# A change to a kernel

A Trainium2 kernel in Tile. Each change is traced through the code before it is run; then its result is given, and at the end why.

## The inputs

From the reference program:

~~~python
D_MODEL = 1024
BATCH = 1
SEQ = 2048
DEPTH = 1
HEAD_DIM = 64
HEADS_PER_GROUP = 8
DILATION_GROUPS = ((128, 1), (512, 4), (2048, 16))
N_GROUPS = len(DILATION_GROUPS)
ATTN_QKV_WIDTH = N_GROUPS * HEADS_PER_GROUP * HEAD_DIM
ATTN_OUT_WIDTH = HEADS_PER_GROUP * HEAD_DIM
BAND_BLOCK = 128
ROPE_THETA = 10000.0
LRU_WIDTH = 1024
LRU_BLOCKS = 16
LRU_BLOCK_WIDTH = LRU_WIDTH // LRU_BLOCKS
CONV_WIDTH = 4
LRU_C = 8.0
N_BRANCHES = 2
SPLIT_SIZES = (ATTN_QKV_WIDTH, ATTN_QKV_WIDTH, ATTN_QKV_WIDTH, ATTN_OUT_WIDTH,
               LRU_WIDTH, LRU_WIDTH, N_BRANCHES * D_MODEL)
IN_WIDTH = sum(SPLIT_SIZES)
SPLIT_POINTS = [int(v) for v in np.cumsum(SPLIT_SIZES)[:-1]]
DEEPNORM_ALPHA = (2.0 * DEPTH) ** 0.25
DEEPNORM_BETA = (8.0 * DEPTH) ** -0.25
LN_EPS = 1e-5
NEG_INF = -1e30
kernel_name = "hybrid_dilated_attn_rglru_deepnorm"
~~~

The reference program's inputs, by name, type and shape:

~~~text
x: float32 [1, 2048, 1024]
w_in: float32 [1, 1024, 9216]
b_in: float32 [1, 9216]
conv_w: float32 [1, 4, 1024]
conv_b: float32 [1, 1024]
lru_wr: float32 [1, 16, 64, 64]
lru_br: float32 [1, 1024]
lru_wi: float32 [1, 16, 64, 64]
lru_bi: float32 [1, 1024]
lru_lambda: float32 [1, 1024]
w_attn_proj: float32 [1, 512, 1024]
w_lru_proj: float32 [1, 1024, 1024]
w_out: float32 [1, 1024, 1024]
b_out: float32 [1, 1024]
ln_gain: float32 [1, 1024]
ln_bias: float32 [1, 1024]
~~~

## The kernel

This version passes the check below. Parts that the changes do not touch are left out, as marked.

~~~python
from contextlib import ExitStack
import concourse.bass as bass
import concourse.tile as tile
from concourse import mybir
from concourse.masks import make_identity
from concourse._compat import with_exitstack
F32 = mybir.dt.float32
F32R = mybir.dt.float32r
AF = mybir.ActivationFunctionType
ALU = mybir.AluOpType
PSUM = bass.MemoryType.PSUM
DRAM = bass.MemoryType.DRAM
P = 128
S = 2048
D = 1024
KT = 8
NCH = 4
CH = 512
HP = 4
NEG = 1e30
ALPHA = 2.0 ** 0.25
EPS = 1e-5
FT_Q, FT_K, FT_V = 0, 12, 24
FT_GA, FT_U, FT_GL, FT_MA, FT_MB = 36, 40, 48, 56, 64
@with_exitstack
def hybrid_block_kernel(ctx: ExitStack, tc: tile.TileContext, a: dict, out: bass.AP):
    nc = tc.nc
    sp, act, dve, pool, pe = nc.sync, nc.scalar, nc.vector, nc.gpsimd, nc.tensor
    def flat(t):
        return t.bitcast(F32)
    dram = ctx.enter_context(tc.tile_pool(name="dram", bufs=1, space=DRAM))
    ga_scr = dram.tile([4 * P, S], F32, name="ga_scr")
    o_scr = [[dram.tile([S, 132], F32, name=f"o_scr{g}{hp}") for hp in range(HP)] for g in range(3)]
    at_scr = dram.tile([4 * P, S], F32, name="at_scr")
    hb_scr = dram.tile([D, S], F32, name="hb_scr")
    mg_scr = dram.tile([2 * D, S], F32, name="mg_scr")
    yb_scr = dram.tile([D, S], F32, name="yb_scr")
    v_scr = [[dram.tile([S, 260], F32, name=f"v_scr{g}{j}") for j in range(2)] for g in range(3)]
    qk_scr = {(n, u): dram.tile([P, S], F32, name=f"{n}_scr{u}") for u in range(12) for n in ("qh", "ql", "k")}
    wl_scr = [dram.tile([P, 7, CH], F32, name=f"wl_scr{p}") for p in range(36)]
    u_scr = [dram.tile([P, CH], F32, name=f"u_scr{i}") for i in range(8)]
    cst = ctx.enter_context(tc.tile_pool(name="cst", bufs=1))
    ident = cst.tile([P, P], F32, name="ident")
    make_identity(nc, ident)
    mask = cst.tile([P, 256], F32, name="mask")
# ... lines 46 to 50 left out
    b72 = cst.tile([P, 72], F32, name="b72")
    pool.dma_start(b72[:, FT_V:], a["b_in"][:, FT_V:])
    pool.dma_start(b72[:, 0:FT_V], a["b_in"].rearrange("(h d) f -> d h f", h=2)[:, :, 0:FT_V])
    bh = cst.tile([P, 72], F32, name="bh")
    bn = cst.tile([P, 72], F32, name="bn")
    lr = cst.tile([P, 8, 8], F32, name="lr")
    pool.dma_start(lr, a["lru_vec"])
    brh = cst.tile([P, 2, 8], F32, name="brh")
    sp2 = cst.tile([P, 8], F32, name="sp2")
    def softplus():
        lam = lr[:, 7, :]
        t = [cst.tile([P, 8], F32, name=f"spt{i}") for i in range(4)]
# ... lines 63 to 76 left out
    X = ctx.enter_context(tc.tile_pool(name="X", bufs=1))
    def big(slot, shape, dt, name):
        return (Y if slot[0] == "Y" else Z if slot[0] == "Z" else X).tile(shape, dt, name=name, tag=slot)
    now = {"n": 0}
    late, pe_late = [], []
    def later(lag, fn):
        late.append((now["n"] + lag, fn))
    def pe_later(lag, fn):
        pe_late.append((now["n"] + lag, fn))
    def run(queue):
        due = [x for x in queue if x[0] <= now["n"]]
        queue[:] = [x for x in queue if x[0] > now["n"]]
        for _, fn in due:
            fn()
    E = mybir.EngineType
    ctx.enter_context(tc.manual_schedule(engines={E.PE, E.Activation, E.DVE, E.Pool, E.SP}))
    UNIT = {1: "A11", 2: "A12", 3: "S4", 4: "A22", 5: "S1", 6: "S2", 7: "S3"}
    BLK = {1: "B11", 2: "B21", 3: "B22", 4: "T4", 5: "T1", 6: "T2", 7: "T3"}
    XSLOT = {"B11": "X2", "B21": "X3", "T2": "X4", "T3": "X5", "T1": "X1", "T4": "X0", "B12": "X0", "B22": "XA"}
    PLAIN = [(fi, k, c) for c in range(2) for k in range(2) for fi in range(2)]
    MID, EDGE = (1, 6, 7, 5, 2, 4, 3), (1, 2, 6, 7, 4, 5, 3)
    stA = ctx.enter_context(ExitStack())
    sl_p = stA.enter_context(tc.tile_pool(name="sl_p", bufs=1))
    ps = stA.enter_context(tc.tile_pool(name="ps", bufs=2, space=PSUM))
    NS, NL = 32, 4
    TRACE = False
    vacant = list(range(NS))
    home = {}
    def take(name, dt=F32R):
        if not vacant:
            raise RuntimeError(f"no slot at {now['n']}: {[x[1].name if hasattr(x[1],'name') else x[1] for x in home.values()]} chains {len(chains)}")
        i = vacant.pop(0)
        t = sl_p.tile([P, CH], dt, tag=f"s{i}", name=name)
        home[id(t)] = (i, t)
        return t
    def give(*ts):
        for t in ts:
            vacant.append(home.pop(id(t))[0])
    def give_sent(*ts):
        for t in ts:
            later(2, lambda t=t: give(t))
    lo_vacant = list(range(NL))
    def take_lo(name):
        i = lo_vacant.pop(0)
        return i, sl_p.tile([P, 2, CH], F32R, tag=f"lo{i}", name=name)
    half_t = cst.tile([P, 1], F32, name="half_t")
    dve.memset(half_t, 0.5)
    one_t = cst.tile([P, 1], F32, name="one_t")
    dve.memset(one_t, 1.0)
    LEN = 2.75
    chains = []
    left = {}
    class Ask:
        def __init__(self, lag=1, need=0, keep=3, cond=None, **eng):
            self.lag, self.need, self.cond, self.eng = lag, need and need + keep, cond, eng
    def spend(**eng):
        for k, v in eng.items():
            left[k] = left.get(k, 0.0) - v
    def start_chain(gen, rank=0):
        chains.append([now["n"], next(gen), gen, now["n"] + rank])
        chains.sort(key=lambda ch: ch[3])
    def run_chains():
        for ch in list(chains):
            while True:
                t, ask, gen, rank = ch
                if now["n"] < t + ask.lag or len(vacant) < ask.need:
                    break
                if ask.cond and not ask.cond():
                    break
                if any(left[e] <= 0 for e in ask.eng):
                    break
                spend(**ask.eng)
                try:
                    ch[:] = [now["n"], next(gen), gen, rank]
                except StopIteration:
                    chains.remove(ch)
                    break
    XB = {}
    xr = {}
    def new_block(n):
        XB[n] = big(XSLOT[n], [P, 4, 2, CH], F32R, f"x{n}") if XSLOT[n] != "XA" else \
            sl_p.tile([P, 4, 2, CH], F32R, tag="XA", name=f"x{n}")
    def hi_lo(n, kk, src, eng=dve):
        t = XB[n][:, kk]
        act.activation(t[:, 0], src, AF.Copy)
        eng.tensor_tensor(out=t[:, 1], in0=src, in1=flat(t[:, 0]), op=ALU.subtract)
    def load_raw(b, c, kk, eng=sp):
        kx = kk + (4 if b[1] == "2" else 0)
        r = xr[b, kk] = take(f"x{b}{c}{kk}", F32)
        eng.dma_start(r, a["xT"][:, kx, c * CH:(c + 1) * CH])
    def drop_raw(b, kk):
        give(xr.pop((b, kk)))
    def tt(eng, out, in0, in1, op):
        eng.tensor_tensor(out=out, in0=in0, in1=in1, op=op)
    U, LO, raw = {}, {}, {}
    def load_w(s, n, eng=sp):
        r = raw[s, n] = take(f"w{n}_{s}", F32)
        eng.dma_start(r.rearrange("p (k f) -> p k f", f=P), w_part(s, "A21" if n[0] == "S" else n))
    def w_part(s, n):
        f = plan[s][1][int(n[1]) - 1][0]
        k = 4 * (int(n[2]) - 1)
        return a["w_in"][f, :, k:k + 4, :]
    def added(s, n, x):
        t = raw[s, n].rearrange("p (k f) -> p k f", f=P)
        pool.dma_start(t, w_part(s, x), accum_op=ALU.add)
    def sums(s):
        def add(n, x, y):
            t = raw[s, n] = take(f"{n}_{s}", F32)
            tt(dve, t, raw[s, x], raw[s, y], ALU.add)
        if plan[s][0]:
            add("S1", "S3", "A22")
        add("S2", "S1", "A11")
        add("S4", "S2", "A12")
        if plan[s][0]:
            tt(dve, raw[s, "S3"], raw[s, "S3"], raw[s, "A11"], ALU.add)
            spend(DVE=2.6)
        else:
            spend(DVE=1.8)
    def by_head(t, mixed=True):
        return t.rearrange("p (k d h) -> p k h d" if mixed else "p (k h d) -> p k h d", h=2, d=64)
    def prep_w(s, j):
        n = units_of(s)[j]
        r = raw.pop((s, n))
        h = take(f"h{n}_{s}")
        heads = by_head if plan[s][4] == "qk" else (lambda t, mixed=True: t)
        act.activation(heads(h), heads(r, False), AF.Copy)
        spend(ACT=.66)
        if (s, j // 2) not in LO:
            LO[s, j // 2] = take_lo(f"l{j}_{s}")
        l = LO[s, j // 2][1][:, j % 2]
        if plan[s][2] is None or not plan[s][0]:
            eng = pool if j % 2 == 0 and plan[s][2] else dve
            tt(eng, heads(l), heads(r, False), heads(flat(h)), ALU.subtract)
            if eng is pool:
                spend(POOL=1.55)
            else:
                spend(DVE=.93)
        give(r)
        U[s, n] = (h, l)
        if plan[s][2] and not plan[s][0] and (j % 2 or j == 6):
            jj = j - j % 2
            t = LO[s, j // 2][1][:, 0:j - jj + 1]
            later(2, lambda: sp.dma_start(wl_scr[plan[s][3]][:, jj:j + 1], flat(t)))
    def load_lo(s, j):
        t = LO[s, j // 2] = take_lo(f"l{j}_{s}")
        n = 1 if j == 6 else 2
        sp.dma_start(flat(t[1][:, 0:n]), wl_scr[plan[s][3]][:, j:j + n])
    def units_of(s):
        return ("A11", "A21", "A12", "A22") if plan[s][2] is None else [UNIT[p] for p in plan[s][2]]
    lo_, up_ = slice(0, 64), slice(64, P)
    CS = {}
    def blocks(t, g):
        return t.rearrange("p (r j) -> p j r", r=4 if g == 1 else 16)
# ... lines 230 to 258 left out
        hi = take("hi" + nm)
        act.activation(hi, flat(rp), AF.Copy, scale=0.125)
        dve.scalar_tensor_tensor(out=rp, in0=flat(rp), scalar=0.125, in1=flat(hi), op0=ALU.mult, op1=ALU.subtract)
        yield Ask()
        for t, part in ((hi, "qh"), (rp, "ql")):
# ... lines 264 to 270 left out
    vs_free = [sl_p.tile([P, 4, 130], F32, name=f"vs{j}") for j in range(2)]
# ... lines 272 to 275 left out
    def v_chain(vt, sgn, f, c):
        g, hp = divmod(f - FT_V, 4)
        st = {}
        def turn():
            tp = st["tp"] = ps.tile([P, 4, P], F32, tag="t", name=f"vtp{f}_{c}", bufs=2)
            for b in range(4):
                pe.transpose(tp[:, b, :], flat(vt)[:, b * P:(b + 1) * P], ident)
            give(vt)
# ... lines 284 to 294 left out
    def store_chain(t, dst):
        yield Ask()
        sp.dma_start(dst, t)
        give_sent(t)
    def mg_chain(y, sgn, f, c, bank=None):
        i = f - FT_MA
        if bank is None:
            yield Ask(lag=0, ACT=.66)
        act.activation(y, y if bank is None else bank, AF.Tanh, scale=0.5 * sgn, bias=bh[:, f:f + 1])
        if now["n"] >= base[NQ - 1]:
            act.dma_start(mg_scr[i * P:(i + 1) * P, c * CH:(c + 1) * CH], y)
            give(y)
            return
        yield Ask()
        sp.dma_start(mg_scr[i * P:(i + 1) * P, c * CH:(c + 1) * CH], y)
        give_sent(y)
# ... lines 311 to 313 left out
        act.activation(t, y, AF.Tanh, scale=0.5 * sgn, bias=bh[:, f:f + 1])
        act.activation(y, y, AF.Identity, scale=0.5 * sgn, bias=bh[:, f:f + 1])
# ... lines 316 to 332 left out
    lrn = cst.tile([P, 4, 8], F32, name="lrn")
    ubs = sl_p.tile([P, 8, 5, 5], F32, name="ubs")
    hst = sl_p.tile([P, 8, 2], F32, name="hst")
    dve.memset(ubs, 0.0)
    dve.memset(hst, 0.0)
    ub_free = [sl_p.tile([P, CH + 4], F32, name=f"ub{j}") for j in range(3)]
    GLG, GW = {}, {}
# ... lines 340 to 342 left out
    def lru(i, c, ub):
# ... lines 344 to 383 left out
        def gates():
            for j in range(2):
                g = ps.tile([P, CH], F32, tag="g", name=f"g{j}{nm}", bufs=2)
                pe.matmul(g, gw[:, 0, j], vh, start=True, stop=False)
                pe.matmul(g, gw[:, 0, j], vl, start=False, stop=False)
                pe.matmul(g, gw[:, 1, j], vh, start=False, stop=True)
                pg.append(g)
            give(vh, vl)
            if c in ((0, 3) if i in put_off else (1, 3)):
                give(GW[i])
# ... lines 394 to 400 left out
        act.activation(e, tr, AF.Exp, scale=sp2n[:, i:i + 1], bias=sp2n[:, i:i + 1])
        act.activation(e, e, AF.Identity, scale=0.5, bias=half_t)
        act.activation(tr, tr, AF.Tanh, scale=sp2[:, i:i + 1], bias=sp2[:, i:i + 1])
# ... lines 404 to 413 left out
        act.activation(tr, tr, AF.Identity, bias=one_t)
# ... lines 415 to 423 left out
        give(tr, s)
        if c == 1 and i in put_off:
            yield Ask(lag=0, need=1, keep=3)
            g = GLG[i, 1] = take("glg" + nm, F32)
# ... lines 428 to 430 left out
        g = GLG.pop((i, c))
        tt(pool, g, g, h, ALU.mult)
        give(h)
        yield Ask()
# ... lines 435 to 446 left out
    for h in range(2):
        for p, (kind, f0, f1) in enumerate(seq):
            plan.append((h, ((f0, kind), (f1, kind)), None if p < 2 else EDGE if p == len(seq) - 1 else MID, p, kind))
    NQ = len(plan)
    ticks = [8 if pl[2] is None else 7 for pl in plan]
    base = [sum(ticks[:s]) for s in range(NQ + 1)]
    def total(dst, bank, u, f, sgn, bias):
        if bias:
            b = (b72 if sgn > 0 else bn)[:, f:f + 1]
            dve.scalar_tensor_tensor(out=dst, in0=bank, scalar=b, in1=u, op0=ALU.add, op1=ALU.add)
        else:
            tt(dve, dst, bank, u, ALU.add)
    def result(s, fi, c, bank, u):
        kind = plan[s][4]
        f = plan[s][1][fi][0]
        sgn = -1.0 if fi else 1.0
        nm = f"{f}_{c}"
        if u is None:
            y = take("y" + nm, F32)
            spend(ACT=.7)
            start_chain(mg_chain(y, 1.0, f, c, bank))
            return
        if kind in ("qk", "v"):
            y = take("y" + nm)
            total(flat(y), bank, u, f, sgn, True)
            start_chain(qk_chain(y, f, c) if kind == "qk" else v_chain(y, sgn, f, c))
        elif kind == "mg":
            y = take("y" + nm, F32)
            total(y, bank, u, f, sgn, False)
            start_chain(mg_chain(y, sgn, f, c))
        elif kind == "ga" or not fi:
            y = take("y" + nm, F32)
            total(y, bank, u, f, sgn, False)
            start_chain(silu_chain(y, sgn, f, c))
        else:
            i = f - FT_U
            if c == 1 and i in put_off:
                y = take("y" + nm, F32)
                total(y, bank, u, f, sgn, True)
                act.activation(ubs[:, i, 2, 0:3], y[:, CH - 3:CH], AF.Copy)
                start_chain(store_chain(y, u_scr[i]))
                return
            ub = ub_free.pop(0)
            total(ub[:, 3:3 + CH], bank, u, f, sgn, True)
            start_chain(lru(i, c, ub), 7 if c % 2 else 0)
    def product(s, j):
        order = plan[s][2]
        if order is None:
            fi, k, c = PLAIN[j]
            n, x, first, last, end = f"A{fi + 1}{k + 1}", XB[f"B{k + 1}{c + 1}"], k == 0, k == 1, c == 1
        else:
            n, x, first, last, end = UNIT[order[j]], XB[BLK[order[j]]], True, True, True
        if first:
            Q["b"] = ps.tile([P, CH], F32, tag="q", name=f"q{j}_{s}", bufs=4)
            if order is None:
                Q["b", fi] = Q["b"]
        bank = Q["b"] if order else Q["b", fi]
        h, l = U[s, n]
        i = 0
        for kk in range(4):
            ks = slice(kk * P, (kk + 1) * P)
            for w, xx in ((h, 0), (h, 1), (l, 0)):
                pe.matmul(bank, w[:, ks], x[:, kk, xx], start=(first and i == 0), stop=(last and i == 11))
                i += 1
            if i == 6:
                run(pe_late)
        if end:
# ... lines 514 to 516 left out
            if u % 2 or u == 6:
                lo_vacant.append(LO.pop((s, u // 2))[0])
    def evacuate(s, j):
        half, _, order, _, _ = plan[s]
        b = Q["b"]
        c0, c1 = 2 * half, 2 * half + 1
        if order is None:
            fi, k, c = PLAIN[j]
            if k:
                result(s, fi, c0 + c, Q["b", fi], None)
            return
        pid = order[j]
        if pid == 1:
            Q["e"] = take(f"e{s}", F32)
            act.activation(Q["e"], b, AF.Copy)
        elif pid == 2:
            result(s, 0, c0, b, Q["e"])
        elif pid == 6:
            Q["u2"] = take(f"u{s}", F32)
            tt(dve, Q["u2"], Q["e"], b, ALU.subtract)
        elif pid == 7:
            Q["u3"] = take(f"v{s}", F32)
            tt(dve, Q["u3"], Q["u2"], b, ALU.add)
        elif pid == 5:
            result(s, 1, c1, b, Q["u3"])
            tt(dve, Q["u2"], Q["u2"], b, ALU.add)
        elif pid == 4:
            result(s, 1, c0, b, Q["u3"])
        else:
            result(s, 0, c1, b, Q["u2"])
        last = {"e": (2, 6), "u2": (3,), "u3": (4, 5)}
        for n, p in last.items():
            if pid in p and all(order.index(x) <= j for x in p):
                give(Q.pop(n))
    Q = {}
    COST = {1: dict(ACT=.66), 2: dict(DVE=.72), 6: dict(DVE=.72), 7: dict(DVE=.72), 5: dict(DVE=1.45), 4: dict(DVE=.72), 3: dict(DVE=.72)}
    events = {}
    def at(t, fn):
        events.setdefault(t, []).append(fn)
    for s in range(1, NQ):
        t0 = base[s] - (3 if plan[s][0] else 4)
        if plan[s][2] is None:
            for d, n in ((4, "A11"), (4, "A21"), (3, "A12"), (3, "A22")):
                at(t0 - d, lambda s=s, n=n: load_w(s, n))
            for j in range(4):
                at(t0 + j, lambda s=s, j=j: prep_w(s, j))
            continue
        if plan[s][0]:
            for d, n in ((5, "A11"), (5, "S3"), (4, "A22"), (4, "A12")):
                at(t0 - d, lambda s=s, n=n: load_w(s, n))
        else:
            for d, n in ((6, "S1"), (6, "S3"), (4, "A11"), (3, "A22"), (3, "A12")):
                at(t0 - d, lambda s=s, n=n: load_w(s, n))
            at(t0 - 4, lambda s=s: added(s, "S1", "A22"))
            at(t0 - 4, lambda s=s: added(s, "S3", "A11"))
        at(t0 - 1, lambda s=s: sums(s))
        for j in range(7):
            if plan[s][0] and j % 2 == 0:
                at(t0 + j - 1, lambda s=s, j=j: load_lo(s, j))
            at(t0 + j, lambda s=s, j=j: prep_w(s, j))
    for s, pl in enumerate(plan):
        if pl[0] and pl[4] == "ug":
            i = pl[1][1][0] - FT_U
            if i not in put_off:
                continue
            at(base[s] - 12, lambda i=i: start_chain(lru(i, 1, None)))
    def one_block(b, kk):
        if kk == 0:
            new_block(b)
        hi_lo(b, kk, xr[b, kk])
        spend(ACT=.6, DVE=.65)
    def block_sums(n):
        for kk in K4:
            r11, r12, r21, r22 = (xr[b, kk] for b in ("B11", "B12", "B21", "B22"))
            if n == "T1":
                tt(dve, r11, r11, r12, ALU.subtract)
            elif n == "T3":
                tt(dve, r12, r22, r12, ALU.subtract)
            elif n == "T2":
                tt(dve, r22, r11, r22, ALU.add)
            else:
                tt(dve, r21, r22, r21, ALU.subtract)
        spend(DVE=2.5)
    SUM_IN = {"T1": "B11", "T3": "B12", "T2": "B22", "T4": "B21"}
    def sum_block(n):
        new_block(n)
        for kk in K4:
            hi_lo(n, kk, xr[SUM_IN[n], kk])
        spend(ACT=2.2, DVE=2.5)
    def drop_block(n):
        for kk in K4:
            drop_raw(SUM_IN[n], kk)
    K4 = range(4)
    def sum_events(t):
        for d, fn, n in ((0, block_sums, "T1"), (1, block_sums, "T3"), (2, block_sums, "T2"), (3, block_sums, "T4"),
                         (4, sum_block, "T2"), (5, sum_block, "T3"), (6, sum_block, "T1")):
            at(t + d, lambda fn=fn, n=n: fn(n))
    E0 = base[len(seq)] - 7
    for d, b, c in ((2, "B11", 2), (4, "B21", 2), (7, "B12", 3), (9, "B22", 3)):
# ... lines 616 to 621 left out
    def drop_cs():
        for t in CS[0] + CS[1]:
            give(t)
    def load_cs(half):
        for k in range(2):
            c = 2 * half + k
            CS[k] = (take(f"cos{c}", F32), take(f"sin{c}", F32))
            for x in range(2):
                for t, n in zip(CS[k], ("cos", "sin")):
                    sp.dma_start(t[64 * x:64 * x + 64], a[n].rearrange("(h x i) s -> x i h s", h=2, x=2)[x][:, :, c * CH:(c + 1) * CH])
    at(12, lambda: load_cs(0))
    at(base[len(seq)] - 10, drop_cs)
    at(base[len(seq)] + 12, lambda: load_cs(1))
    USLOT = (("X4", "X3", "X2"), ("Y0", "X1", "X0"))
    VSLOT = {(0, 0): "X5", (2, 0): "Y1", (1, 0): "Y2", (0, 1): "X5", (2, 1): "Y1", (1, 1): "Y2"}
    zero = [False, False]
    B2 = {}
    units = {}
    def unit(u):
        return (0, 2, 1)[u % 3], u // 3
    def unit_parts(u):
        sl = USLOT[u % 2]
        g, hp = unit(u)
        q = {(n, h): qk_scr[n, 4 * g + hp].rearrange("(d h) s -> h d s", h=2)[h] for n in ("qh", "ql", "k") for h in range(2)}
        def k_part(h, hs, os):
            def fn():
                if h == 0:
                    units[u] = [None, big(sl[1], [P, 2, S], F32R, f"B{u}")]
                    if u < 2:
                        B2[u] = big(sl[2], [P, 2, S], F32R, f"C{u}")
                        pool.memset(flat(B2[u][up_, 0]), 0.0)
                        pool.memset(flat(B2[u][lo_, 1]), 0.0)
                    units[u].append(B2[u % 2])
                _, B1, b2 = units[u]
                sp.dma_start(flat(b2[hs, h]), q["k", h])
                def split(t):
                    if (u, h) == (0, 0):
                        act.activation(B1[hs, h, t], flat(b2[hs, h, t]), AF.Copy)
                        act.activation(B1[os, h, t], flat(B1[hs, h, t]), AF.Copy)
                        eng = dve
                    else:
                        pool.tensor_copy(B1[hs, h, t], flat(b2[hs, h, t]))
                        pool.tensor_copy(B1[os, h, t], flat(B1[hs, h, t]))
                        eng = pool
                    eng.tensor_tensor(out=b2[hs, h, t], in0=flat(b2[hs, h, t]), in1=flat(B1[hs, h, t]), op=ALU.subtract)
                later(3, lambda: split(slice(0, S // 2)))
                later(4, lambda: split(slice(S // 2, S)))
            return fn
        def q_part(hs, h, n):
            def fn():
                if (hs, h) == (lo_, 0):
                    units[u][0] = big(sl[0], [P, 2, S], F32R, f"A{u}")
                sp.dma_start(flat(units[u][0][hs, h]), q[n, h])
            return fn
        return [k_part(0, lo_, up_), k_part(1, up_, lo_), q_part(lo_, 0, "qh"), q_part(up_, 0, "ql"),
                q_part(lo_, 1, "ql"), q_part(up_, 1, "qh")]
    VT = {}
    def v_parts(g, j):
        src = v_scr[g][j]
        def part(i):
            def fn():
                if i == 0:
                    VT[g, j] = big(VSLOT[g, j], [P, 16, 260], F32, f"V{g}{j}")
                V = VT[g, j]
                if g == 0:
                    sp.dma_start(V[:, 4 * i:4 * i + 4], src[i * CH:(i + 1) * CH].rearrange("(n p) f -> p n f", p=P))
                elif g == 1:
                    sp.dma_start(V[:, 4 * i:4 * i + 4], src[i * CH:(i + 1) * CH].rearrange("(j r) f -> j r f", r=4))
                else:
                    sp.dma_start(V[:, 4 * i:4 * i + 4], src.rearrange("(i r) f -> i r f", r=16)[:, 4 * i:4 * i + 4])
            return fn
        return [part(i) for i in range(4)]
    def biases():
        dve.tensor_scalar(out=bh, in0=b72, scalar1=0.5, scalar2=None, op0=ALU.mult)
        dve.tensor_scalar(out=bn, in0=b72, scalar1=-1.0, scalar2=None, op0=ALU.mult)
    def scales():
        dve.tensor_scalar(out=brh, in0=lr[:, 5:7, :], scalar1=0.5, scalar2=None, op0=ALU.mult)
        dve.tensor_scalar(out=lrn, in0=lr[:, 0:4, :], scalar1=-1.0, scalar2=None, op0=ALU.mult)
        softplus()
        dve.tensor_scalar(out=sp2n, in0=sp2, scalar1=-2.0, scalar2=None, op0=ALU.mult)
    sp2n = cst.tile([P, 8], F32, name="sp2n")
    left.update(PE=0.0, ACT=0.0, DVE=0.0, POOL=0.0)
# ... lines 704 to 722 left out
    at(0, lambda: prep_w(0, 3))
    at(1, biases)
    at(2, lambda: [one_block("B12", kk) for kk in K4])
    at(3, lambda: [one_block("B22", kk) for kk in K4])
    sum_events(5)
    at(14, lambda: sum_block("T4"))
    for d, n in ((10, "T2"), (11, "T3"), (12, "T1"), (15, "T4")):
        at(d, lambda n=n: drop_block(n))
    at(13, scales)
    for t in sorted(early):
        for fn in early[t]:
            at(max(t, 0), fn)
    first, second, firstv = unit_parts(0), unit_parts(1), v_parts(0, 0)
    low = NS
    where = [(s, j) for s in range(NQ) for j in range(ticks[s])]
    for T, (s, j) in enumerate(where):
        now["n"] = T
        for k in ("PE", "ACT", "DVE", "POOL"):
            left[k] = min(left[k], 0.0) + LEN
        if plan[s][2]:
            spend(**COST[plan[s][2][j]])
        product(s, j)
        for fn in events.pop(T, []):
            fn()
        run(late)
        run_chains()
        if s == NQ - 1:
            for fn in ((), (), first[:2], first[2:], firstv, second[:1], second[1:2])[j]:
                fn()
        evacuate(s, j)
        low = min(low, len(vacant))
        if TRACE:
            print(T, s, j, plan[s][4], len(vacant), len(lo_vacant), len(chains), {k: round(v, 1) for k, v in left.items()})
    n = len(where)
    while chains or late or pe_late:
        now["n"] = n
        for k in left:
            left[k] = LEN
        run(pe_late)
        run(late)
        run_chains()
        n += 1
        assert n < len(where) + 60, (len(chains), late, pe_late)
    now["n"] = n
    assert not events, events
    stA.close()
    stB = ctx.enter_context(ExitStack())
    at_p = stB.enter_context(tc.tile_pool(name="at_p", bufs=2, reuse_waits="tile"))
    Y = stB.enter_context(tc.tile_pool(name="Y", bufs=1, reuse_waits="tile"))
    aps = stB.enter_context(tc.tile_pool(name="aps", bufs=2, space=PSUM, reuse_waits="tile"))
    def prev(g, n):
        if g == 0:
            return n - 1 if n >= 1 else None
        if g == 1:
            return n - 4 if n >= 4 else None
        return None
    st = {}
    def step_s(m):
        u, n = divmod(m, 16)
        g, _ = unit(u)
        A, B1, b2 = units[u]
        pv = prev(g, n)
        lo = 0 if pv is not None else P
        s = aps.tile([P, 2, 256], F32, tag="s", name=f"s{m}", bufs=3)
        if n % 4 == 0:
            st["osb"] = at_p.tile([P, 4, 132], F32, tag="osb", name=f"osb{m}", bufs=6)
        osb = st["osb"]
        for h in range(2):
            q = A[:, h, n * P:(n + 1) * P]
            for i, B in enumerate((B1, b2)):
                if g == 2:
                    k = B[:, h].rearrange("p (c r i) -> p r c i", c=4, r=16)[:, max(n - 1, 0):n + 1]
                elif pv is None:
                    k = B[:, h, n * P:(n + 1) * P]
                elif g == 0:
                    k = B[:, h, (n - 1) * P:(n + 1) * P]
                else:
                    c, r = divmod(n, 4)
                    k = B[:, h, (c - 1) * CH:(c + 1) * CH].rearrange("p (c r j) -> p r c j", c=2, r=4)[:, r]
                pe.matmul(s[:, h, (0 if g == 2 and n else lo):256], q, k, start=(i == 0), stop=(i == 1))
        p = at_p.tile([P, 2, 256], F32, tag="p", name=f"p{m}", bufs=5)
        for h in range(2):
            mm = osb[:, n % 4, 130 + h:131 + h]
            dve.tensor_tensor_reduce(out=p[:, h, lo:256], in0=s[:, h, lo:256], in1=mask[:, lo:256],
                                     scale=1.0, scalar=3e38, op0=ALU.add, op1=ALU.min, accum_out=mm)
            act.activation(p[:, h, lo:256], p[:, h, lo:256], AF.Exp, scale=-1.0, bias=mm)
        st["p", m] = (p, lo, osb)
    def step_t(m):
        p, lo, osb = st["p", m]
        pt = aps.tile([P, 4, P], F32, tag="t", name=f"pt{m}", bufs=3)
        ptb = at_p.tile([P, 4, P], F32, tag="pt", name=f"ptb{m}", bufs=3)
        for h in range(2):
            for x in range(lo // P, 2):
                pe.transpose(pt[:, 2 * h + x, :], p[:, h, x * P:(x + 1) * P], ident)
        dst, src = ptb, pt
        if lo:
            dst, src = (t.rearrange("p (h x) f -> p h x f", x=2)[:, :, 1, :] for t in (ptb, pt))
        if m % 3 == 1 or m % 3 and not 176 <= m < 187:
            act.activation(dst, src, AF.Copy)
        else:
            dve.tensor_copy(dst, src)
        st["t", m] = ptb
    def step_v(m):
        u, n = divmod(m, 16)
        g, hp = unit(u)
        V = VT[g, hp // 2]
        vo = 130 * (hp % 2)
        p, lo, osb = st.pop(("p", m))
        ptb = st.pop(("t", m))
        if n % 2 == 0:
            st["o"] = aps.tile([P, 2, 130], F32, tag="o", name=f"o{m}", bufs=2)
        o = st["o"]
        pv = prev(g, n)
        for h in range(2):
            for x in range(lo // P, 2):
                kb = n if x else pv
                pe.matmul(o[:, n % 2, h * 65:h * 65 + 65], ptb[:, 2 * h + x, :], V[:, kb, vo + h * 65:vo + h * 65 + 65],
                          start=(x == lo // P), stop=(x == 1))
        if n % 2:
            b = n % 4 - 1
            dve.tensor_copy(osb[:, b:b + 2, 0:130], o)
        if n % 4 == 3:
            dst = o_scr[g][hp]
            if g == 0:
                dst = dst[(n - 3) * P:(n + 1) * P].rearrange("(b q) f -> q b f", b=4)
            elif g == 1:
                c = n // 4
                dst = dst[c * CH:(c + 1) * CH].rearrange("(q r) f -> q r f", r=4)
            else:
                dst = dst.rearrange("(q r) f -> q r f", r=16)[:, n - 3:n + 1]
            later(2, lambda: act.dma_start(dst, osb))
    WL, WA, WO, HH, AT = {}, {}, {}, {}, {}
    cur = {"rc": at_p}
    def rc(name):
        return cur["rc"].tile([P, CH], F32, tag="rc", name=name, bufs=(4 if cur["rc"] is at_p else 6))
    def split(h, l, r, scale=None, eng=dve):
        if scale is None:
            act.activation(h, r, AF.Copy)
            eng.tensor_tensor(out=l, in0=r, in1=flat(h), op=ALU.subtract)
        else:
            act.activation(h, r, AF.Copy, scale=scale)
            dve.scalar_tensor_tensor(out=l, in0=r, scalar=scale, in1=flat(h), op0=ALU.mult, op1=ALU.subtract)
    def prep_wl(f):
        if f % 2 == 0:
            WL["t"] = big(("X2", "X0", "X1", "X5")[f // 2], [P, 2, 2, 8, P], F32R, f"wl{f}")
        t = WL[f] = WL["t"][:, f % 2]
        for j in range(2):
            ks = slice(4 * j, 4 * j + 4)
            r = rc(f"wlr{f}{j}").rearrange("p (k f) -> p k f", f=P)
            sp.dma_start(r, a["w_f1"][f, :, 4 + 4 * j:8 + 4 * j, :])
            later(1, lambda r=r, ks=ks: split(t[:, 0, ks], t[:, 1, ks], r, 0.5))
    def load_h(c, k):
        if k % 4 == 0:
            HH["t"] = big((("X3", "X4"), ("Z0", "Z1"))[c % 2][k // 4], [P, 4, 2, CH], F32R, f"h{c}{k}")
        t = HH[c, k] = HH["t"][:, k % 4]
        r = rc(f"hr{c}{k}")
        sp.dma_start(r, hb_scr[k * P:(k + 1) * P, c * CH:(c + 1) * CH])
        eng = pool if c == 0 else dve
        later(1 if c else 2, lambda: split(t[:, 0], t[:, 1], r, eng=eng))
    NB = 12 * 16
    for fn in second[2:] + v_parts(2, 0):
        fn()
    VORD = {0: (1, 0), 4: (0, 1), 5: (2, 1), 6: (1, 1)}
    loads = []
    for m in range(NB + 4):
        u, n = divmod(m, 16)
        run(late)
        if m < NB:
            step_s(m)
        if 3 <= m < NB + 3:
            step_t(m - 3)
        if m >= 4:
            step_v(m - 4)
        if n == 0 and 1 <= u <= 10:
            loads += unit_parts(u + 1)
        if n == 7 and u in VORD:
            loads += v_parts(*VORD[u])
        if loads:
            loads.pop(0)()
        if u == 11 and n in (1, 2):
            prep_wl(n - 1)
        if u == 11 and 3 <= n < 11:
            load_h(0, n - 3)
        now["n"] += 1
    now["n"] += 9
    run(late)
    stB.close()
    Z = ctx.enter_context(tc.tile_pool(name="Z", bufs=1, reuse_waits="tile"))
    rc_p = ctx.enter_context(tc.tile_pool(name="rc_p", bufs=6, reuse_waits="tile"))
    fp = ctx.enter_context(tc.tile_pool(name="fp", bufs=2, space=PSUM, reuse_waits="tile"))
    stC = ctx.enter_context(ExitStack())
    cb_p = stC.enter_context(tc.tile_pool(name="cb_p", bufs=3, reuse_waits="tile"))
    cur["rc"] = rc_p
    def gt(name):
        return rc_p.tile([P, CH], F32, tag="gt", name=name, bufs=3)
    def combine(c, hp):
        cs = slice(c * CH, (c + 1) * CH)
        nm = f"{c}{hp}"
        oc = cb_p.tile([P, 3, 4, 132], F32, tag="oc", name="oc" + nm)
        for g in range(3):
            sp.dma_start(oc[:, g], o_scr[g][hp][cs].rearrange("(j r) f -> j r f", r=4))
        mm = oc[:, :, :, 130:132]
        ov = [oc[:, g, :, 1:129] for g in range(3)]
        M = cb_p.tile([P, 4, 2], F32, tag="cM", name="cM" + nm)
        E_ = cb_p.tile([P, 3, 4, 2], F32, tag="cE", name="cE" + nm)
        L = cb_p.tile([P, 3, 4, 2], F32, tag="cL", name="cL" + nm)
        cg = {}
        def weights():
            dve.tensor_tensor(out=M, in0=mm[:, 0], in1=mm[:, 1], op=ALU.min)
            dve.tensor_tensor(out=M, in0=M, in1=mm[:, 2], op=ALU.min)
            for g in range(3):
                dve.tensor_tensor(out=E_[:, g], in0=M, in1=mm[:, g], op=ALU.subtract)
            act.activation(E_, E_, AF.Exp)
        def norm():
            ga = cb_p.tile([P, CH], F32, tag="ga", name="ga" + nm)
            sp.dma_start(ga, ga_scr[hp * P:(hp + 1) * P, cs])
            cg["ga"] = ga
            for g in range(3):
# ... lines 941 to 945 left out
            for g in range(3):
                dve.tensor_tensor(out=E_[:, g], in0=E_[:, g], in1=M, op=ALU.mult)
                o = ov[g].rearrange("p r (e d) -> p r e d", e=2)
                pool.tensor_tensor(out=o, in0=o, in1=E_[:, g].unsqueeze(3).broadcast_to([P, 4, 2, 64]), op=ALU.mult)
            pool.tensor_tensor(out=ov[0], in0=ov[0], in1=ov[1], op=ALU.add)
            pool.tensor_tensor(out=ov[0], in0=ov[0], in1=ov[2], op=ALU.add)
        def turn():
            tp = fp.tile([P, 4, P], F32, tag="ct", name="ctp" + nm, bufs=1)
            for r in range(4):
                pe.transpose(tp[:, r, :], oc[:, 0, r, 1:129], ident)
            def gate():
                ga = cg["ga"]
                gv = ga.rearrange("p (j r) -> p r j", r=4)
                dve.tensor_tensor(out=gv, in0=gv, in1=tp, op=ALU.mult)
                later(1, lambda: sp.dma_start(at_scr[hp * P:(hp + 1) * P, cs], ga))
            gate()
        later(1, weights)
        later(2, norm)
        pe_later(4, turn)
    def prep_wa(f):
        if f % 4 == 0:
            WA["t"] = big(("X3", "X4")[f // 4], [P, 4, 2, 4, P], F32R, f"wa{f}")
        t = WA[f] = WA["t"][:, f % 4]
        r = rc(f"war{f}").rearrange("p (k f) -> p k f", f=P)
        sp.dma_start(r, a["w_f1"][f, :, 0:4, :])
        later(1, lambda: split(t[:, 0], t[:, 1], r, 0.5))
    def prep_wo(k, j):
        if k % 2 == 0 and j == 0:
            WO["t"] = big(("Z2", "X0", "X1", "X5")[k // 2], [P, 2, 2, D], F32R, f"wo{k}")
        t = WO[k] = WO["t"][:, k % 2]
        cs = slice(j * CH, (j + 1) * CH)
        r = rc(f"wor{k}{j}")
        sp.dma_start(r, a["w_out"][k * P:(k + 1) * P, cs])
        later(1, lambda: split(t[:, 0, cs], t[:, 1, cs], r))
    def load_at(c, k):
        if k == 0:
            AT[c] = big("X2", [P, 4, 2, CH], F32R, f"at{c}")
        t = AT[c]
        r = rc(f"atr{c}{k}")
        sp.dma_start(r, at_scr[k * P:(k + 1) * P, c * CH:(c + 1) * CH])
        later(1, lambda: split(t[:, k, 0], t[:, k, 1], r))
    cmb = {3 + (3 * i) // 2: divmod(i, 4) for i in range(16)}
    wo = [(k, j) for k in range(8) for j in range(2)]
    GB = {}
    def load_gb(n):
        c, f = divmod(n, 8)
        GB[n] = gt(f"gB{n}")
        sp.dma_start(GB[n], mg_scr[D + f * P:D + (f + 1) * P, c * CH:(c + 1) * CH])
    def yb_job(n):
        c, f = divmod(n, 8)
        cs = slice(c * CH, (c + 1) * CH)
        run(late)
        if n + 1 < 32:
            load_gb(n + 1)
        yb = fp.tile([P, CH], F32, tag="y", name=f"yb{c}{f}", bufs=4)
        for k in range(8):
            xx = HH[c, k]
            pe.matmul(yb, WL[f][:, 0, k], xx[:, 0], start=(k == 0), stop=False)
            pe.matmul(yb, WL[f][:, 0, k], xx[:, 1], start=False, stop=False)
            pe.matmul(yb, WL[f][:, 1, k], xx[:, 0], start=False, stop=(k == 7))
            if k == 3:
                run(pe_late)
        gb = GB.pop(n)
        dve.scalar_tensor_tensor(out=gb, in0=gb, scalar=1.0, in1=yb, op0=ALU.add, op1=ALU.mult)
        later(1, lambda: sp.dma_start(yb_scr[f * P:(f + 1) * P, cs], gb))
        now["n"] += 1
    load_gb(0)
    for n in range(32):
        c, f = divmod(n, 8)
        if n < 6:
            prep_wl(n + 2)
# ... lines 1017 to 1027 left out
    for _ in range(5):
# ... lines 1029 to 1033 left out
    vx_p = ctx.enter_context(tc.tile_pool(name="vx_p", bufs=1, reuse_waits="tile"))
    vec = []
    for j in range(3):
        t = vx_p.tile([P, D], F32, name=f"vec{j}")
        sp.dma_start(t, a["vecs"][j:j + 1, :].broadcast_to([P, D]))
        vec.append(t)
    epst = cst.tile([P, 1], F32, name="epst")
    dve.memset(epst, EPS)
    ME, YG, XR, MS = {}, {}, {}, {}
    def load_ya(i):
        c, f = divmod(i, 8)
        cs = slice(c * CH, (c + 1) * CH)
        YG[i] = gt(f"gA{i}"), rc(f"ybr{i}")
        sp.dma_start(YG[i][0], mg_scr[f * P:(f + 1) * P, cs])
        sp.dma_start(YG[i][1], yb_scr[f * P:(f + 1) * P, cs])
    def ya_job(i):
        c, f = divmod(i, 8)
        if i + 2 < 32:
            load_ya(i + 2)
        ga, yb = YG.pop(i)
        ya = fp.tile([P, CH], F32, tag="y", name=f"ya{c}{f}", bufs=4)
        for k in range(4):
            xx = AT[c][:, k]
            pe.matmul(ya, WA[f][:, 0, k], xx[:, 0], start=(k == 0), stop=False)
            pe.matmul(ya, WA[f][:, 0, k], xx[:, 1], start=False, stop=False)
            pe.matmul(ya, WA[f][:, 1, k], xx[:, 0], start=False, stop=(k == 3))
# ... lines 1060 to 1063 left out
    def load_xr(tt):
        XR[tt] = vx_p.tile([P, D], F32, tag="x", name=f"x{tt}", bufs=3)
        sp.dma_start(XR[tt], a["x"][tt * P:(tt + 1) * P, :])
    def split_m(tt, ks=slice(0, 8)):
        c, b = divmod(tt, 4)
        m = ME[c][:, ks, b * P:(b + 1) * P]
        if ks.start == 0:
            MS[tt] = tuple(vx_p.tile([P, 8, P], F32R, tag=t, name=f"{t}{tt}", bufs=2) for t in ("mh", "ml"))
        mh, ml = (t[:, ks] for t in MS[tt])
        act.activation(mh, m, AF.Copy)
        dve.tensor_tensor(out=ml, in0=m, in1=flat(mh), op=ALU.subtract)
    def out_job(tt):
# ... lines 1076 to 1080 left out
        for hf in range(2):
            hs = slice(hf * CH, (hf + 1) * CH)
            z = fp.tile([P, CH], F32, tag="z", name=f"z{tt}{hf}", bufs=3)
# ... lines 1084 to 1092 left out
        st_ = cst.tile([P, 2, 6], F32, tag="st", name=f"st{tt}", bufs=2)
# ... lines 1094 to 1097 left out
        mv = cst.tile([P, 4], F32, tag="mv", name=f"mv{tt}", bufs=2)
# ... lines 1099 to 1129 left out
    def bring_at(c):
        for k in range(4):
            if c < NCH:
                load_at(c, k)
        now["n"] += 1
# ... lines 1135 to 1153 left out
    def ft(v):
        return v.reshape(8, P).T
    def blockdiag(w):
        z = np.zeros((8, P, P), w.dtype)
        for g in range(16):
            f, e = divmod(g, 2)
            z[f, 64 * e:64 * e + 64, 64 * e:64 * e + 64] = w[g]
        return z
# ... lines 1162 to 1178 left out
def kernel(**inputs):
# ... lines 1180 to 1185 left out
    arrays, aps = {}, {}
    for name, v in lay.items():
        arrays[f"in_{name}_dram"] = v
        aps[name] = nc.dram_tensor(f"in_{name}_dram", v.shape, _mybir.dt.from_np(v.dtype), kind="ExternalInput").ap()
    out = nc.dram_tensor("out_0_dram", (S, D), _mybir.dt.float32, kind="ExternalOutput").ap()
# ... lines 1191 to 1195 left out
~~~

## The check

Each version is built for the chip and then run in the instruction-level simulator with its race detector on. The run must end, and the outputs must be finite and agree with the reference within bounds. A version can fail by a data race, a semaphore race, a deadlock, NaN or inf, wrong values, a read of memory that it has not written, or a refusal by the build. The simulator fills memory that was never written with NaN and refuses most reads of bytes that still belong to an earlier tile. Tile gives a tile its slot at its first write; tiles of one tag take their slots in the order in which the code first writes them, while other ready work may be reordered; a deadlock over slots is found when the kernel is built.

## Change 1, to the kernel above

~~~diff
--- before.py
+++ after.py
@@ -572,7 +572,7 @@
         at(t0 - 1, lambda s=s: sums(s))
         for j in range(7):
             if plan[s][0] and j % 2 == 0:
-                at(t0 + j - 1, lambda s=s, j=j: load_lo(s, j))
+                at(t0 + (3 if s == NQ - 1 and j == 6 else j - 1), lambda s=s, j=j: load_lo(s, j))
             at(t0 + j, lambda s=s, j=j: prep_w(s, j))
     for s, pl in enumerate(plan):
         if pl[0] and pl[4] == "ug":
@@ -632,49 +632,51 @@
     at(12, lambda: load_cs(0))
     at(base[len(seq)] - 10, drop_cs)
     at(base[len(seq)] + 12, lambda: load_cs(1))
-    USLOT = (("X4", "X3", "X2"), ("Y0", "X1", "X0"))
-    VSLOT = {(0, 0): "X5", (2, 0): "Y1", (1, 0): "Y2", (0, 1): "X5", (2, 1): "Y1", (1, 1): "Y2"}
-    zero = [False, False]
-    B2 = {}
+    USLOT = (("X3", "X4"), ("Y0", "X1"))
+    VSLOT = {(0, 0): "X0", (2, 0): "Y1", (1, 0): "Y2", (0, 1): "X0", (2, 1): "Y1", (1, 1): "Y2"}
+    KR = {}
     units = {}
     def unit(u):
         return (0, 2, 1)[u % 3], u // 3
-    def unit_parts(u):
-        sl = USLOT[u % 2]
+    def k_parts(u):
         g, hp = unit(u)
-        q = {(n, h): qk_scr[n, 4 * g + hp].rearrange("(d h) s -> h d s", h=2)[h] for n in ("qh", "ql", "k") for h in range(2)}
-        def k_part(h, hs, os):
+        src = qk_scr["k", 4 * g + hp].rearrange("(d h) s -> h d s", h=2)
+        def part(h, hs):
             def fn():
+                if h == 0 and u % 2 == 0:
+                    KR["t"] = big(("X2", "X5")[u // 2 % 2], [P, 2, S], F32R, f"C{u}")
                 if h == 0:
-                    units[u] = [None, big(sl[1], [P, 2, S], F32R, f"B{u}")]
-                    if u < 2:
-                        B2[u] = big(sl[2], [P, 2, S], F32R, f"C{u}")
-                        pool.memset(flat(B2[u][up_, 0]), 0.0)
-                        pool.memset(flat(B2[u][lo_, 1]), 0.0)
-                    units[u].append(B2[u % 2])
-                _, B1, b2 = units[u]
-                sp.dma_start(flat(b2[hs, h]), q["k", h])
-                def split(t):
-                    if (u, h) == (0, 0):
-                        act.activation(B1[hs, h, t], flat(b2[hs, h, t]), AF.Copy)
-                        act.activation(B1[os, h, t], flat(B1[hs, h, t]), AF.Copy)
-                        eng = dve
-                    else:
-                        pool.tensor_copy(B1[hs, h, t], flat(b2[hs, h, t]))
-                        pool.tensor_copy(B1[os, h, t], flat(B1[hs, h, t]))
-                        eng = pool
-                    eng.tensor_tensor(out=b2[hs, h, t], in0=flat(b2[hs, h, t]), in1=flat(B1[hs, h, t]), op=ALU.subtract)
-                later(3, lambda: split(slice(0, S // 2)))
-                later(4, lambda: split(slice(S // 2, S)))
+                    units[u] = [None, None, KR["t"][:, u % 2]]
+                sp.dma_start(flat(units[u][2][hs]), src[h])
             return fn
-        def q_part(hs, h, n):
+        return [part(0, lo_), part(1, up_)]
+    def k_split(u, i, fast=False):
+        h, x = i % 2, i // 2
+        hs, os = ((lo_, up_), (up_, lo_))[h]
+        if i == 0:
+            units[u][1] = big(USLOT[u % 2][1], [P, 2, S], F32R, f"B{u}")
+        def piece(t):
+            if unit(u)[0] == 2:
+                return t.rearrange("p (c x) -> p c x", c=4)[:, :, 256 * x:256 * x + 256]
+            return t[:, 1024 * x:1024 * x + 1024]
+        raw_, own, other = piece(units[u][2][hs]), piece(units[u][1][hs, h]), piece(units[u][1][os, h])
+        if fast:
+            act.activation(own, flat(raw_), AF.Copy)
+            act.activation(other, flat(own), AF.Copy)
+        else:
+            pool.tensor_copy(own, flat(raw_))
+            pool.tensor_copy(other, flat(own))
+        (dve if fast else pool).tensor_tensor(out=raw_, in0=flat(raw_), in1=flat(own), op=ALU.subtract)
+    def q_parts(u):
+        g, hp = unit(u)
+        q = {n: qk_scr[n, 4 * g + hp].rearrange("(d h) s -> h d s", h=2) for n in ("qh", "ql")}
+        def part(hs, h, n):
             def fn():
                 if (hs, h) == (lo_, 0):
-                    units[u][0] = big(sl[0], [P, 2, S], F32R, f"A{u}")
-                sp.dma_start(flat(units[u][0][hs, h]), q[n, h])
+                    units[u][0] = big(USLOT[u % 2][0], [P, 2, S], F32R, f"A{u}")
+                sp.dma_start(flat(units[u][0][hs, h]), q[n][h])
             return fn
-        return [k_part(0, lo_, up_), k_part(1, up_, lo_), q_part(lo_, 0, "qh"), q_part(up_, 0, "ql"),
-                q_part(lo_, 1, "ql"), q_part(up_, 1, "qh")]
+        return [part(lo_, 0, "qh"), part(up_, 0, "ql"), part(lo_, 1, "ql"), part(up_, 1, "qh")]
     VT = {}
     def v_parts(g, j):
         src = v_scr[g][j]
@@ -732,7 +734,9 @@
     for t in sorted(early):
         for fn in early[t]:
             at(max(t, 0), fn)
-    first, second, firstv = unit_parts(0), unit_parts(1), v_parts(0, 0)
+    firstv = v_parts(0, 0)
+    begin = {0: k_parts(0), 1: q_parts(0), 2: k_parts(1), 4: firstv[:1], 5: firstv[1:]}
+    splits = {3: ((0, True), (1, False)), 4: ((2, True), (3, False))}
     low = NS
     where = [(s, j) for s in range(NQ) for j in range(ticks[s])]
     for T, (s, j) in enumerate(where):
@@ -747,8 +751,10 @@
         run(late)
         run_chains()
         if s == NQ - 1:
-            for fn in ((), (), first[:2], first[2:], firstv, second[:1], second[1:2])[j]:
+            for fn in begin.get(j, ()):
                 fn()
+            for i, fast in splits.get(j, ()):
+                k_split(0, i, fast)
         evacuate(s, j)
         low = min(low, len(vacant))
         if TRACE:
@@ -789,17 +795,18 @@
         osb = st["osb"]
         for h in range(2):
             q = A[:, h, n * P:(n + 1) * P]
-            for i, B in enumerate((B1, b2)):
+            hs = (lo_, up_)[h]
+            for i, (qq, B) in enumerate(((q, B1[:, h]), (q[hs], b2[hs]))):
                 if g == 2:
-                    k = B[:, h].rearrange("p (c r i) -> p r c i", c=4, r=16)[:, max(n - 1, 0):n + 1]
+                    k = B.rearrange("p (c r i) -> p r c i", c=4, r=16)[:, max(n - 1, 0):n + 1]
                 elif pv is None:
-                    k = B[:, h, n * P:(n + 1) * P]
+                    k = B[:, n * P:(n + 1) * P]
                 elif g == 0:
-                    k = B[:, h, (n - 1) * P:(n + 1) * P]
+                    k = B[:, (n - 1) * P:(n + 1) * P]
                 else:
                     c, r = divmod(n, 4)
-                    k = B[:, h, (c - 1) * CH:(c + 1) * CH].rearrange("p (c r j) -> p r c j", c=2, r=4)[:, r]
-                pe.matmul(s[:, h, (0 if g == 2 and n else lo):256], q, k, start=(i == 0), stop=(i == 1))
+                    k = B[:, (c - 1) * CH:(c + 1) * CH].rearrange("p (c r j) -> p r c j", c=2, r=4)[:, r]
+                pe.matmul(s[:, h, (0 if g == 2 and n else lo):256], qq, k, start=(i == 0), stop=(i == 1))
         p = at_p.tile([P, 2, 256], F32, tag="p", name=f"p{m}", bufs=5)
         for h in range(2):
             mm = osb[:, n % 4, 130 + h:131 + h]
@@ -880,7 +887,7 @@
         eng = pool if c == 0 else dve
         later(1 if c else 2, lambda: split(t[:, 0], t[:, 1], r, eng=eng))
     NB = 12 * 16
-    for fn in second[2:] + v_parts(2, 0):
+    for fn in q_parts(1) + v_parts(2, 0) + k_parts(2):
         fn()
     VORD = {0: (1, 0), 4: (0, 1), 5: (2, 1), 6: (1, 1)}
     loads = []
@@ -893,8 +900,12 @@
             step_t(m - 3)
         if m >= 4:
             step_v(m - 4)
+        if 1 <= n <= 4 and u <= 10:
+            k_split(u + 1, n - 1)
         if n == 0 and 1 <= u <= 10:
-            loads += unit_parts(u + 1)
+            loads += q_parts(u + 1)
+        if n == 0 and 1 <= u <= 9:
+            loads += k_parts(u + 2)
         if n == 7 and u in VORD:
             loads += v_parts(*VORD[u])
         if loads:
~~~

### Trace

1. Hunks, in order.
- H1: `load_lo(s, 6)` of the last pass moves from `t0+5` to `t0+3`; touches `lo_vacant` (NL = 4), `wl_scr`.
- H2: `USLOT` shrinks to (X3, X4)/(Y0, X1); V of g = 0 moves X5 → X0; raw k goes to a shared tile `C{u}` [P, 2, S] in X2/X5; the `pool.memset` pair and `later(3/4, split)` are removed; `k_parts`, `k_split`, `q_parts` are new.
- H3/H4: `begin` and `splits` place the loads and splits of unit 0 and the raw k loads of unit 1 in ticks j = 0..5 of the last pass.
- H5: the second score matmul uses `q[hs]`, `b2[hs]` (64 partitions) into PSUM tag "s".
- H6/H7: `k_parts(2)` before the loop; `k_split(u+1)` at n = 1..4; q and k loads queued at n = 0.

2. H1: does `lo_vacant.pop(0)` run dry? With b = `base[NQ-1]`, t0 = b−3, so loads fall at b−4, b−2, b, b. Pass s−1 releases in `product` on `u % 2 or u == 6`; the line defining u is left out, but with u as unit index these are b−6, b−4, b−2, b−1. `product` runs before `events`. Held: at b−4 two old plus one new = 3; at b−2 one old plus two = 3; at b four new = 4 = NL. It fits exactly, and `prep_w(s, 6)` finds `(s, 3)` in `LO`.

3. H4: is each X slot taken after its block's last product? EDGE = (1,2,6,7,4,5,3) reads B11/X2, B21/X3, T2/X4, T3/X5, T4/X0, T1/X1, B22/XA at j = 0..6.
- j = 0: C0 in X2, after `product(s, 0)`.
- j = 1: A0 in X3, after B21's product.
- j = 2: unit 1 writes `KR["t"][:, 1]`, no new tile.
- j = 3: B0 in `USLOT[0][1]` = X4, last read at j = 2.
- j = 4: V00 in X0, after T4's product in the same tick.
Every new first write follows the old tile's last read in program order.

4. Reads of `qk_scr` move earlier: k of unit 0 from j = 2 to 0, q from 3 to 1, k of unit 1 (index 4·2+0 = 8) from 5 to 2. The stores sit in `qk_chain` and `seq`, both left out. The printed lines show the last pass handling `mg` (`now["n"] >= base[NQ - 1]` in `mg_chain`) and `drop_cs` releasing cos/sin ten ticks before a half ends, three before its final pass starts. No printed line places a store after these reads; this stays an unverified risk.

5. Python state. `units[u]` is created in `k_parts` part 0. `q_parts(0)` at j = 1 follows it at j = 0; `q_parts(1)` follows j = 2; `q_parts(u+1)` at loop u follows `k_parts(u+1)` popped during u−1 (or before the loop for unit 2). `KR["t"]` for odd u is the tile of u−1, since parts run in rising u. `Y` exists before `q_parts(1)` asks for Y0.

6. Loop slots, run by hand.
- C tiles: units 0,1 X2; 2,3 X5; 4,5 X2; 6,7 X5; 8,9 X2; 10,11 X5.
- u = 0: `k_split(1, 0..3)` at m = 1..4 makes B1 in X1 (T1 finished); raw k1 was loaded at j = 2.
- u = 1: pops are q2 at n = 0..3 (A2 in X3, A0 last read m = 15), k3 at n = 4, 5 into C2[:, 1]. B2 takes X4; B0 last read m = 15.
- u = 2: C4 takes X2 at m = 36; C0 last read by `step_s(31)`. `k_split(3)` at m = 33..36 reads k3, loaded at m = 20, 21.
- u = 9: k11 at n = 4, 5; u = 10: q11 and `k_split(11)`; `step_s(176)` then has all three tiles.
- Six loads drain by n = 5, before `v_parts` at n = 7.
- V01 takes X0 at m = 71; V00's last `step_v(63)` runs at m = 67.
- u = 11: `prep_wl(0)` takes X2 (C8 last read m = 159); `load_h` takes X3, X4 (A10, B10 last read m = 175). C10 in X5 and B11 in X1 stay live until m = 191, and `prep_wl` reaches X1, X5 only after the loop.
No slot is requested while its holder has a later reader.

7. Coverage of `k_split`: i = 0..3 gives (h, x) = (0,0), (1,0), (0,1), (1,1). For g ≠ 2 the pieces are columns 0:1024 and 1024:2048; for g = 2 columns 0:256 and 256:512 of each of four 512 chunks. Both cover S. `own` writes B[hs, h], `other` writes B[os, h], so all of B is written. Each raw element is subtracted once. C[:, u%2] gets lo_ from head 0 and up_ from head 1, so `b2[hs]` reads only written bytes; the memsets served zero halves that no longer exist.

8. Operands of the splits: all SBUF, legal for Pool. `in0=flat(raw_)` and `in1=flat(own)` both start at `hs`, the same quadrant, as the Trainium skill's "VectorE: DVE Perf Modes" requires. The Pool sequence copy, copy, subtract reads what the previous instruction wrote; these are tracked accesses on pool tiles, so Tile emits the waits. With `later(3/4)` gone, the DMA-to-split wait is still a tile dependency.

9. H5 values. h = 0: A[lo_] = qh, A[up_] = ql, B1 holds k_hi on both halves, giving (qh+ql)·k_hi; then `q[lo_]` = qh times `b2[lo_]` = k_lo. h = 1: `part(up_, 1, "qh")` puts qh on up_, matched with `b2[up_]` = k_lo of head 1. The sum equals the old zero-padded one. Shapes: `b2` is [P, S], `B1[:, h]` is [P, S]; for g = 2, n = 0 gives 1·4·32 = 128 columns into 128:256, n > 0 gives 256. Both operands start on the same partition, 0 or 64. `start=True` for h = 1 clears the bank's bits only after h = 0's group has ended.

10. H5 bank question: `s` is 2·256·4 = 2048 bytes, one bank. Is it written from two row tiles at once? The Trainium skill's "PSUM — Partial Sum Buffer" states that writes from different row tiles of one tiling mode into one bank collide. The PE order is: rows 0–127 (h0), rows 0–63 (h0), rows 0–127 (h1), rows 64–127 (h1). The two half-array matmuls are never neighbours: `(q, B1[:, h])` for h = 1 lies between them and occupies both row halves, and "TensorE: Matmul & The Clock Gate" states that matmuls start and end in program order. The next `step_s` goes to another of three slots and also opens full-array. Whether a detector still pairs the two half tiles, the Trainium skill does not say.

11. Space: X0 grows from 16384 to 16·260·4 = 16640 bytes; X5 shrinks from 16640 to 16384. Y and PSUM tags keep their sizes, so the totals are equal.

12. Weighing. No fault certain on every schedule was found. Possible ones, in the order met: a refusal of the 64-partition float32r matmul at build; an early `qk_scr` read (step 4); a row-tile bank conflict (step 10). The riskiest new access is `pe.matmul(s[:, h, ...], qq, k, ...)` with `q[hs]`, `b2[hs]`, closed by the full-array first entry of `enumerate(((q, B1[:, h]), (q[hs], b2[hs])))` separating the two half tiles. The forecast is a pass, with moderate confidence.

Verdict before the run: it passes the check (chance of passing: 60 in 100).

### Result

The version failed with a data race.

~~~text
PsumBankConflict: PSUM bank conflict (core 0): PE WRITE(s0_14101) and the earlier PE WRITE(s0_14101) both use PSUM bank 0, partitions 0-31, and nothing orders them: the earlier instruction is PE instruction #6482 and engine PE is only synchronized with PE instructions through #6444. PSUM collision: two Tensor Engine matmuls from different row tiles (stationary operands at SBUF partitions 0 and 64, tiling mode 64x128) write the same PSUM bank quadrant (partitions 0-127 and 0-127) without ordering. The PE array runs different row tiles of one tiling mode concurrently; on trn2 this is NRT error 1004 (PSUM_COLLISION) at 4 or more fp32 columns per matmul and silently wrong sums at 1-2 columns.
Prior Instruction I-14104 :  PE Matmult wait:S[DMAHW6_49]>=1984 out=[dt.float32@s0_14101_set+128:[[512, 128], [1, 128]]] in=[dt.float32r@C0_13942_set:[[4096, 64], [1, 128]], dt.float32r@A0_13962_set:[[4096, 64], [1, 128]]] start_tensor_calc=False stop_tensor_calc=True tile_size=(64, 128) tile_position=(0, 0)  update:S[PE_49]++1
Current Instruction I-14106 :  PE Matmult wait:S[Pool_49]>=272 out=[dt.float32@s0_14101_set+384:[[512, 128], [1, 128]]] in=[dt.float32r@C0_13942_set+262144:[[4096, 64], [1, 128]], dt.float32r@A0_13962_set+264192:[[4096, 64], [1, 128]]] start_tensor_calc=False stop_tensor_calc=True tile_size=(64, 128) tile_position=(64, 0)  update:S[PE_49]++1
~~~

## Trying a fix

The message pairs I-14104 and I-14106, both writing s0_14101 in bank 0 at tile positions (0, 0) and (64, 0), mode 64x128. They are the second matmuls of the two heads in step_s(0), with `q[hs]` and `b2[hs]` at offsets +128 and +384 of `s`. `[P, 2, 256]` in F32 is 2048 bytes, so both heads share one bank. The changed pair `(q[hs], b2[hs])` set it off. Step 10 raised this and dismissed it: the full-array matmul between the two and queue order do not count as ordering across row tiles. Giving each of the two 64-row tiles its own PSUM tile would cure it. The zero-padded operand would also cure it, but would undo the compact raw k tile. One tile per head keeps the change; no other printed matmul uses half the partitions.

~~~diff
--- before.py
+++ after.py
@@ -790,5 +790,5 @@
         pv = prev(g, n)
         lo = 0 if pv is not None else P
-        s = aps.tile([P, 2, 256], F32, tag="s", name=f"s{m}", bufs=3)
+        s = [aps.tile([P, 256], F32, tag="s", name=f"s{m}_{h}", bufs=3) for h in range(2)]
         if n % 4 == 0:
             st["osb"] = at_p.tile([P, 4, 132], F32, tag="osb", name=f"osb{m}", bufs=6)
@@ -807,9 +807,9 @@
                     c, r = divmod(n, 4)
                     k = B[:, (c - 1) * CH:(c + 1) * CH].rearrange("p (c r j) -> p r c j", c=2, r=4)[:, r]
-                pe.matmul(s[:, h, (0 if g == 2 and n else lo):256], qq, k, start=(i == 0), stop=(i == 1))
+                pe.matmul(s[h][:, (0 if g == 2 and n else lo):256], qq, k, start=(i == 0), stop=(i == 1))
         p = at_p.tile([P, 2, 256], F32, tag="p", name=f"p{m}", bufs=5)
         for h in range(2):
             mm = osb[:, n % 4, 130 + h:131 + h]
-            dve.tensor_tensor_reduce(out=p[:, h, lo:256], in0=s[:, h, lo:256], in1=mask[:, lo:256],
+            dve.tensor_tensor_reduce(out=p[:, h, lo:256], in0=s[h][:, lo:256], in1=mask[:, lo:256],
                                      scale=1.0, scalar=3e38, op0=ALU.add, op1=ALU.min, accum_out=mm)
             act.activation(p[:, h, lo:256], p[:, h, lo:256], AF.Exp, scale=-1.0, bias=mm)
~~~

Each head's matmuls now stay in a bank of their own. A slot returns after three tiles, thus to the other head, but its new first write waits for the vector read of the old tile, which itself waits for that tile's matmuls. Each 1024-byte tile pads to one bank, so 3 + 3 + 2 banks still make 8. Every slot wait points backward in program order. Later units and the early scratch reads remain possible hidden faults, so a pass is likely but not certain. Chance of passing: 84 in 100.

The patched version passed the check.

The pass confirms that one bank per head cures the fault, and that the early `qk_scr` reads of step 4 and the 64-row matmuls hold in this check; the patched version was not run on a chip. The change's layout and loads stay. Each of the three score slots now holds one head, so together they hold one and a half steps where they held three.

## Why change 1 failed

The rule is that of the PSUM page cited in step 10: different row tiles may not write one bank at once, and software must synchronize them. Before the change, the halves zeroed by `pool.memset` kept both score matmuls at 128 rows, so one bank was safe. That page records error 1004 at 4 or more columns when such writes overlap; here there are 128. Whether an interposed full-array matmul prevents the overlap on a chip was not run.

The trace in hindsight. Step 10 found the bank and the pair, then closed it wrongly on two statements that are each true: "The two half-array matmuls are never neighbours" and that matmuls start and end in program order. It took ordered starts and ends plus an interposed matmul for synchronization. The cited TensorE page shows row-tiled matmuls overlapping while they keep that order.

The step admitted that the detector's view was unknown, yet step 12 named the access the riskiest new one and still called it "closed".

Step 7's "the memsets served zero halves that no longer exist" missed their second role: they let the second matmul use all 128 rows. The early `qk_scr` reads of step 4, kept in the patched version, did no harm in the check.

To carry over. When a change makes matmuls use different row tiles, as 64-row operands starting at partitions 0 and 64 do, look for two that write the same PSUM bank and 32-partition quadrant. Give each row tile its own bank, or put a synchronization between the writes. PE program order, even with a full-array matmul in between, is not accepted by the check as ordering them.
